# A change to a kernel

A Trainium2 kernel in raw Bass. Each change is traced through the code before it is run; then its result is given, and at the end why.

## The inputs

From the reference program:

~~~python
D_MODEL = 1024
BATCH = 1
SEQ = 256
DEPTH = 2
D_CONV_A = 512
CONV_A_WIDTH = 3
D_CONV_B = 512
CONV_B_WIDTH = 31
N_HEADS = 16
HEAD_DIM = 64
D_ATTN = N_HEADS * HEAD_DIM
BLOCK_Q = 128
N_GROUPS = 4
EXPERTS_PER_GROUP = 8
N_EXPERTS = N_GROUPS * EXPERTS_PER_GROUP
TOP_K = 2
D_EXPERT = 512
ROW_CHUNK = 256
LN_EPS = 1e-5
DEEPNORM_ALPHA = (2 * DEPTH) ** 0.25
DEEPNORM_BETA = (8 * DEPTH) ** -0.25
N_EVEN = (DEPTH + 1) // 2
N_ODD = DEPTH // 2
D_IN_EVEN = 3 * D_CONV_A + 2 * D_CONV_B
D_MIX_EVEN = D_CONV_A + D_CONV_B
RMS_EPS = 1e-6
ROPE_THETA = 500000.0
SSD_HEAD_DIM = 64
SSD_D_INNER = D_MODEL
SSD_HEADS = SSD_D_INNER // SSD_HEAD_DIM
SSD_GROUPS = 4
SSD_D_STATE = 128
SSD_CONV = 4
SSD_CHUNK = 256
SSD_CONV_DIM = SSD_D_INNER + 2 * SSD_GROUPS * SSD_D_STATE
DIL_PAIRS = ((128, 1), (512, 4), (2048, 16))
DIL_HEAD_DIM = 64
DIL_HEADS_PER_GROUP = 8
DIL_HEADS = DIL_HEADS_PER_GROUP * len(DIL_PAIRS)
DIL_QKV = DIL_HEADS * DIL_HEAD_DIM
MOBA_HEAD_DIM = 64
def setup_inputs(seed=0):
    out = dict(first_inputs(seed))
    for name, value in second_inputs(seed + 1).items():
        if name != "x":
            out[name + "_2"] = value
    return out
def setup_inputs(seed=0):
    import zlib
    import numpy as np
    out = dict(_drawn_inputs(seed))
    spreads = {}
    factors = {'even_conv_b_bias': 3.97,
     'even_norm_b_b': 7.411,
     'router_group_b': 8.0,
     'router_expert_b': 6.291,
     'even_conv_b_2': 6.188,
     'even_q_norm_2': 8.0,
     'even_k_norm_2': 8.0,
     'odd_norm_w_2': 5.751,
     'odd_q_norm_2': 8.0,
     'odd_k_norm_2': 8.0}
    for name, (base, spread) in spreads.items():
        noise = np.random.default_rng([zlib.crc32(name.encode()), seed]).standard_normal(out[name].shape)
        drawn = base * np.exp(spread * noise) if base else spread * noise
        out[name] = jnp.asarray(drawn.astype(out[name].dtype))
    for name, factor in factors.items():
        out[name] = (out[name] * factor).astype(out[name].dtype)
    return out
~~~

## The kernel

This version passes the check below. Parts that the changes do not touch are left out, as marked.

~~~python
from contextlib import ExitStack
import numpy as np
import concourse.bass as bass
from concourse import mybir
F32 = mybir.dt.float32
I32 = mybir.dt.int32
ALU = mybir.AluOpType
ACT = mybir.ActivationFunctionType
AX = mybir.AxisListType.X
P = 128
TOK = 256
D = 1024
KT = D // P
ALPHA = 4 ** 0.25
# ... lines 15 to 24 stand in the diff
HEAD_COLS = 384
# ... lines 26 to 32 stand in the diff
TURN = {name: n for n, name in enumerate(TURNS)}
def layout(items):
    at, out = 0, {}
    for name, n in items:
# ... lines 37 to 39 left out
CONST, CONST_WORDS = layout([
    ("ident", P), ("alpha", P), ("upto", P), ("ones", P), ("before", P), ("from_on", P),
    ("mean", P), ("iota", SLOTS), ("rev8", 8), ("rev4", 4), ("stick_mul", HEAD_COLS),
    ("stick_add", HEAD_COLS), ("ssd_add", HEAD_COLS), ("att_add", 4 * HEAD_COLS),
    ("cos", 16), ("sin", 16)])
PARAM, PARAM_WORDS = layout([
    ("conv_a", 4 * CONV_A), ("conv_b", 4 * CONV_B), ("conv_bb", 4), ("norm_g", 4), ("norm_b", 4),
    ("router_w", 2 * KT * 36), ("router_b", 72), ("dt_w", KT * 16), ("conv2_w", 64),
    ("conv2_b", 16), ("norm4", 8), ("norm5", 8), ("ssd_norm", 8), ("dt_b", 16), ("a_log", 16),
    ("d_skip", 16), ("qk4", 128), ("qk5", 128)])
def constants():
# ... lines 51 to 57 left out
    put("ident", row == col)
# ... lines 59 to 64 left out
    put("iota", np.broadcast_to(np.arange(SLOTS), (P, SLOTS)))
    put("rev8", np.broadcast_to(8 - np.arange(8), (P, 8)))
    put("rev4", np.broadcast_to(4 - np.arange(4), (P, 4)))
# ... lines 68 to 88 left out
def build(nc, a, out, first=0, last=5):
    on = range(first, last + 1)
# ... lines 91 to 98 left out
    with ctx:
# ... lines 100 to 102 left out
        def sem(name):
            if name not in sems:
                sems[name] = ctx.enter_context(nc.semaphore(name))
            return sems[name]
        ring = sb("ring", RING * SLOT_WORDS)
# ... lines 108 to 110 left out
        xT_w = sb("xT", KT * TOK)
        ln_w = sb("ln_rows", 2 * D)
        arena = sb("arena", ARENA)
        ps = ctx.enter_context(nc.psum_tensor("ps", [P, 8, 512], F32))
        def bank(b):
            return ps[:, b, :]
        def C(name):
            return con[:, CONST[name][0]:CONST[name][1]]
        def Q(name):
            return par[:, PARAM[name][0]:PARAM[name][1]]
        class Region:
            def __init__(self, at=0, whole=None, size=ARENA):
                self.at, self.whole, self.size = at, arena if whole is None else whole, size
            def __call__(self, words, pattern=None, **dims):
# ... lines 125 to 127 left out
                return v.rearrange(pattern, **dims) if pattern else v
        ident, ones = C("ident"), C("ones")
        x = x_w[:, :].rearrange("p (t c) -> p t c", t=2)
        xT = xT_w[:, :].rearrange("p (k t) -> p k t", k=KT)
        lnr = ln_w[:, :].rearrange("p (r c) -> p r c", r=2)
        slot8 = [ring[:, s * SLOT_WORDS:(s + 1) * SLOT_WORDS].rearrange("p (k n) -> p k n", k=8)
                 for s in range(RING)]
        slot4 = [ring[:, s * SLOT_WORDS:(s + 1) * SLOT_WORDS].rearrange("p (k n) -> p k n", k=4)
                 for s in range(RING)]
        sm = Region(whole=sb("small", 640), size=640)
        stats = sm(24, "p (t n s) -> p t n s", t=2, n=2)
        mv = sm(4, "p (t s) -> p t s", t=2)
        rstd = sm(2, "p (t s) -> p t s", t=2)
        lg = sm(72, "p (t n) -> p t n", t=2)
        gm = sm(2, "p (t n) -> p t n", t=2)
        ge = sm(8, "p (t n) -> p t n", t=2)
        gate = sm(2, "p (t n) -> p t n", t=2)
        g1h = sm(8, "p (t n) -> p t n", t=2)
        tie4 = sm(8, "p (t n) -> p t n", t=2)
        picked = sm(64, "p (t g j) -> p t g j", t=2, g=4)
        el = sm(16, "p (t n) -> p t n", t=2)
        tie8 = sm(16, "p (t n) -> p t n", t=2)
        top = sm(4, "p (n t o) -> p n t o", n=2, t=2)
        one_hot = sm(32, "p (n t j) -> p n t j", n=2, t=2)
        dexp = sm(2, "p (t n) -> p t n", t=2)
        w12 = sm(4, "p (n t o) -> p n t o", n=2, t=2)
        s8 = sm(16, "p (t n) -> p t n", t=2)
# ... lines 155 to 161 stand in the diff
        cnt_i = sb("cnt_i", 1, I32)
        root_w = sb("root_w", 3 * TOK)
        x_in = sem("x_in")
        const_in = sem("const_in")
        ln_in = sem("ln_in")
        w_in = [sem(f"w_in{s}") for s in range(RING)]
        chunk_done = sem("chunk_done")
# ... lines 169 to 172 left out
        def arrive(eng, g):
            eng.wait_ge(w_in[g % RING], 16 * (g // RING + 1))
        def wait_x(eng, stage):
            if stage == first:
                eng.wait_ge(x_in, 16)
            else:
                eng.wait_ge(x_ready, stage - first)
        class Steps:
            def __init__(self, eng, name):
                self.eng, self.sem, self.n = eng, sem(name), 0
# ... lines 183 to 185 left out
            def settle(self):
                if self.n:
                    self.eng.wait_ge(self.sem, self.n)
            def settle_but(self, n):
                self.eng.wait_ge(self.sem, self.n - n)
# ... lines 191 to 194 left out
        cv_mixT = r(KT * TOK, "p (k t) -> p k t", k=KT)
# ... lines 196 to 198 left out
        cv_sq = r(4 * TOK, "p (m t) -> p m t", m=4)
        cv_a = r(3 * 4 * TOK, "p (c m t) -> p c m t", c=3, m=4)
        cv_apad = r(4 * (TOK + CONV_A - 1), "p (m t) -> p m t", m=4)
# ... lines 202 to 213 stand in the diff
        sk_qk = r(2 * KT * TOK, "p (k t) -> p k t", k=2 * KT)
        sk_v = r(2 * D, "p (t c) -> p t c", t=2)
        sk_az = r(2 * HEAD_COLS, "p (b c) -> p b c", b=2)
# ... lines 217 to 243 left out
        at_qkT = r(KT * TOK, "p (k t) -> p k t", k=KT)
# ... lines 245 to 253 left out
        def stat(n0, n, **dims):
            return at_stat[:, n0:n0 + n].rearrange(
                "p (g t h) -> p g t h" if "g" in dims else "p (t h) -> p t h", **dims)
# ... lines 257 to 271 left out
        up_v = a["expert_w_up"].rearrange("l e (k p) n -> l e p k n", p=P)
        down_v = a["expert_w_down"].rearrange("l e (k p) n -> l e p k n", p=P)
# ... lines 274 to 294 left out
        def _(sp):
            sp.dma_start(x, a["x"][0].rearrange("(t p) c -> p t c", p=P)).then_inc(x_in, 16)
            def load(g, wide, src):
                if g >= RING:
# ... lines 299 to 334 stand in the diff
                else:
                    for n, (wide, src) in enumerate(streamed(stage)):
                        load(base[stage] + n, wide, src)
            sp.wait_ge(x_ready, len(on))
            sp.dma_start(out_v, x).then_inc(sem("out_stored"), 16)
            sp.wait_ge(sem("out_stored"), 16)
        @block.gpsimd
        def _(pool):
            pool.wait_ge(const_in, 32)
            for n, stage in enumerate(on):
                if stage <= MOE1:
# ... lines 346 to 348 left out
                    for k, v in enumerate((a[f"ln_{kind}_g"], a[f"ln_{kind}_b"])):
                        pool.dma_start(lnr[:, k, :], v[stage // 2:stage // 2 + 1, :]
                                       .broadcast_to([P, D])).then_inc(ln_in, 16)
                if stage == STICK:
                    for h in range(SB_HEADS):
# ... lines 354 to 356 left out
                        pool.tensor_tensor(sk_spm[:, h % 2, :], sk_sp[:, h % 2, :],
                                           C("stick_mul"), ALU.mult).then_inc(sem("sk_spm"), 1)
        @block.tensor
        def _(pe):
            def transposes(name, src):
                for b in range(4):
                    t, kk = b // 2, b % 2
                    for j in range(4):
                        k = 4 * kk + j
                        ins = pe.transpose(bank(b)[:, j * P:(j + 1) * P],
                                           src[:, t, k * P:(k + 1) * P], ident)
# ... lines 368 to 370 left out
            def channels(g, b0):
                arrive(pe, g)
                w = slot8[g % RING]
                for m in range(4):
                    o = ps[:, b0 + m // 2, (m % 2) * TOK:(m % 2 + 1) * TOK]
                    for k in range(KT):
                        ins = pe.matmul(o, w[:, k, m * P:(m + 1) * P], xT[:, k, :],
                                        start=(k == 0), stop=(k == KT - 1))
                ins.then_inc(chunk_done, 1)
            def tokens(g, b0):
# ... lines 381 to 386 left out
                ins.then_inc(chunk_done, 1)
# ... lines 388 to 392 left out
            def output(g0, n_chunks, mixT, scale):
                residual(scale)
                for c in range(n_chunks):
                    arrive(pe, g0 + c)
                    w = slot4[(g0 + c) % RING]
                    for t in range(2):
                        for n in range(2):
                            for k in range(4):
                                ins = pe.matmul(
                                    bank(2 * t + n), mixT[:, 4 * c + k, t * P:(t + 1) * P],
                                    w[:, k, n * 512:(n + 1) * 512], start=False,
                                    stop=(c == n_chunks - 1 and k == 3), skip_group_check=True)
                    ins.then_inc(chunk_done, 1)
            def conv_mixers():
# ... lines 407 to 419 left out
                for m in range(4):
                    ins = pe.matmul(ps[:, 0, 0:TOK], C("mean"), cv_g[:, m, :],
# ... lines 422 to 424 left out
                for m in range(4):
                    ins = pe.matmul(ps[:, 1, 0:TOK], C("mean"), cv_sq[:, m, :],
# ... lines 427 to 430 left out
                output(g + 5, 2, cv_mixT, C("alpha"))
            def moe_round(tag, rnd, first_g, chunk, arrived):
                def s(name):
                    return sem(f"{tag}_{name}")
                def gather(half):
                    for k in range(4):
                        for t in range(2):
                            kk = 4 * half + k
                            ins = pe.matmul(ps[:, 6 + half, k * P:(k + 1) * P],
                                            x[:, t, kk * P:(kk + 1) * P],
# ... lines 441 to 486 stand in the diff
                                            yg[:, n * 512:(n + 1) * 512], start=False,
                                            stop=False, skip_group_check=True)
                    ins.then_inc(s("scattered"), 1)
            def experts(stage, layer):
# ... lines 491 to 493 left out
                rw = Q("router_w").rearrange("p (l k n) -> p l k n", l=2, k=KT)
                for t in range(2):
                    for k in range(KT):
                        ins = pe.matmul(ps[:, 4, t * 36:(t + 1) * 36], xT[:, k, t * P:(t + 1) * P],
                                        rw[:, layer, k, :], start=(k == 0), stop=(k == KT - 1))
                ins.then_inc(sem("logits"), 1)
                residual(C("alpha"))
                pe.wait_ge(sem("chosen"), layer_no(stage))
                pe.matmul(ps[:, 5, 0:32], C("before"), s32[:, 0, :], start=True, stop=True)
                pe.matmul(ps[:, 5, 32:64], ones, s32[:, 0, :], start=True, stop=False)
                pe.matmul(ps[:, 5, 32:64], C("before"), s32[:, 1, :], start=False, stop=True)
                pe.matmul(ps[:, 5, 64:96], ones, s32[:, 0, :], start=True, stop=False)
                pe.matmul(ps[:, 5, 64:96], ones, s32[:, 1, :], start=False, stop=True)\
                    .then_inc(sem("ranked"), 1)
# ... lines 508 to 524 stand in the diff
                transposes("x2", x)
                wait_T("x2")
                for c in range(4):
                    if c >= 2:
# ... lines 529 to 534 left out
                def z(h):
# ... lines 536 to 539 left out
                    k = sk_qk[p0:p0 + 64, KT + h // 2, :]
# ... lines 541 to 543 left out
                def later(h):
                    pe.wait_ge(sem("sk_spm"), h + 1)
                    b, m = 2 + h % 2, sk_spm[:, h % 2, :]
                    pe.matmul(ps[:, b, 0:TOK], C("from_on"), m[:, 0:TOK], start=True, stop=False,
                              skip_group_check=True)
                    pe.matmul(ps[:, b, P:TOK], ones, m[:, TOK:HEAD_COLS], start=False, stop=True,
                              skip_group_check=True)
                    pe.matmul(ps[:, b, TOK:HEAD_COLS], C("from_on"), m[:, TOK:HEAD_COLS],
                              start=True, stop=True).then_inc(sem("sk_later"), 1)
                def mix(h):
# ... lines 554 to 557 left out
                    pe.matmul(ps[p0:p0 + 64, b, 0:TOK], sk_v[:, 0, h * 64:(h + 1) * 64],
                              w[:, 0:TOK], start=True, stop=False, skip_group_check=True)
                    pe.matmul(ps[p0:p0 + 64, b, P:TOK], sk_v[:, 1, h * 64:(h + 1) * 64],
                              w[:, TOK:HEAD_COLS], start=False, stop=True,
                              skip_group_check=True).then_inc(sem("sk_o"), 1)
# ... lines 563 to 569 left out
                pe.wait_ge(sem("sk_oT"), KT)
# ... lines 571 to 626 left out
            def ssd_dilated():
# ... lines 628 to 669 left out
                def run_sum(h):
# ... lines 671 to 673 left out
                    pe.matmul(o, av[:, 0, h:h + 1].broadcast_to([P, P]),
                              con[:, CONST["upto"][0]:CONST["ones"][1]], start=True, stop=False,
                              skip_group_check=True)
                    pe.matmul(ps[:, 4 + h % 2, P:TOK], av[:, 1, h:h + 1].broadcast_to([P, P]),
                              C("upto"), start=False, stop=True,
                              skip_group_check=True).then_inc(sem("ss_sum"), 1)
# ... lines 680 to 707 left out
            def block_attention():
# ... lines 709 to 726 left out
                output(g + 8, 2, mixT12, ident)
# ... lines 728 to 733 left out
        def _(act):
            step = Steps(act, "act_step")
            roots = [0]
            def move_T(name, dst, scale=1.0):
                for b in (0, 2):
                    act.wait_ge(transposed, 4 * turn[name] + b + 1)
                    act.activation(dst[:, 0:4, (b // 2) * P:(b // 2 + 1) * P],
                                   bank(b).rearrange("p (k c) -> p k c", k=4), ACT.Copy,
                                   scale=scale).then_inc(moved_T, 1)
            def done(g):
                act.wait_ge(chunk_done, g + 1)
# ... lines 745 to 752 left out
            def conv_mixers():
# ... lines 754 to 758 left out
                for c in range(3):
                    done(g + 2 + c)
                    act.activation(cv_a[:, c].rearrange("p (b m) t -> p b (m t)", b=2),
                                   two_banks(4 + 2 * (c % 2)), ACT.Copy)\
# ... lines 763 to 765 left out
                for m in range(4):
                    act.activation(cv_mixT[:, 4 + m, :], cv_g[:, m, :], ACT.Silu,
                                   bias=Q("norm_b")[:, m:m + 1], scale=Q("norm_g")[:, m:m + 1])\
                        .then_inc(sem("cv_mixed"), 1)
                root(2)
# ... lines 771 to 792 stand in the diff
                act.activation(ge, ge_m, ACT.Exp).then_inc(sem("g_exp"), 1)
                act.wait_ge(sem("gap"), layer_no(stage))
                act.activation(dexp[:, :, 0], gap, ACT.Exp).then_inc(sem("d_exp"), 1)
                moe_round(f"m{layer}", 0, chunk_done, base[stage])
# ... lines 797 to 805 stand in the diff
                move_T("x2", xT)
                for c in range(4):
                    done(g + c)
                    act.activation(sk_qk[:, 4 * c:4 * c + 4].rearrange("p (b m) t -> p b (m t)", b=2),
                                   two_banks(4 + 2 * (c % 2)), ACT.Copy,
                                   scale=0.125 if c < 2 else 1.0).then_inc(sem("sk_qk"), 1)
                for c in range(2):
                    done(g + 4 + c)
                    act.activation(sk_v[:, :, c * 512:(c + 1) * 512], two_banks(4 + 2 * c),
                                   ACT.Copy).then_inc(sem("sk_v"), 1)
# ... lines 816 to 831 left out
                def move_o(pr):
                    act.wait_ge(sem("sk_o"), 2 * pr + 2)
                    act.activation(sk_mixT[:, pr, :], ps[:, 4 + pr % 2, 0:TOK], ACT.Copy)\
# ... lines 835 to 843 left out
            def attention(grp, g, lse):
                def squares(n, b):
                    act.wait_ge(chunk_done, n + 1)
# ... lines 847 to 851 left out
                act.wait_ge(chunk_done, g + 2)
                act.activation(at_v, two_banks(2), ACT.Copy).then_inc(sem("at_v"), 1)
# ... lines 854 to 888 left out
            def ssd_dilated():
# ... lines 890 to 897 left out
                for c in range(4):
                    done(g + c)
                    for m in range(4):
                        src = ps[:, 4 + 2 * (c % 2) + m // 2, (m % 2) * TOK:(m % 2 + 1) * TOK]
# ... lines 902 to 908 left out
                for m in range(16):
                    act.wait_ge(sem("ss_conv"), m + 1)
                    act.activation(xa[:, m, :], xa[:, m, :], ACT.Silu).then_inc(sem("ss_silu"), 1)
                for c in range(2):
                    done(g + 4 + c)
                    act.activation(ss_z[:, :, c * 512:(c + 1) * 512], two_banks(4 + 2 * c),
                                   ACT.Silu).then_inc(sem("ss_z"), 1)
# ... lines 916 to 938 left out
            def block_attention():
# ... lines 940 to 943 left out
                for c in range(2):
                    done(g + 6 + c)
                    act.activation(at_g5[:, :, c * 512:(c + 1) * 512], two_banks(4 - 2 * c),
                                   ACT.Silu).then_inc(sem("at_g"), 1)
# ... lines 948 to 955 left out
        def _(dve):
# ... lines 957 to 973 left out
            def inv_root(o, i, scale, eps):
                n = int(np.prod(o.shape[1:]))
                dims = {2: "p (a) -> p a", 3: "p (a b) -> p a b"}[len(o.shape)]
# ... lines 977 to 1004 left out
            def taps(src, dst, w, n, bias=None):
                for k in range(n):
                    for m in range(4):
# ... lines 1008 to 1016 left out
                        else:
                            ins = dve.tensor_scalar(dst[:, m, :], src[:, m, 0:TOK],
                                                    w[:, m * n:m * n + 1], None, mul)
                        step.add(ins)
            def conv_mixers():
# ... lines 1022 to 1025 left out
                dve.wait_ge(chunk_done, g + 2)
# ... lines 1027 to 1035 left out
                dve.sem_inc(sem("cv_convolved"), 1)
# ... lines 1037 to 1043 left out
                step.run(dve.tensor_tensor(
                    cv_g, cv_g, ps[:, 0:1, 0:TOK].broadcast_to([P, 4, TOK]), sub))
# ... lines 1046 to 1048 left out
                dve.tensor_tensor(cv_g, cv_g, cv_rstd.unsqueeze(1).broadcast_to([P, 4, TOK]), mul)\
                    .then_inc(sem("cv_normed"), 1)
                dve.wait_ge(chunk_done, g + 7)
                layer_norm(CONV)
            def first_max(values, n, rev, vmax, one):
                tie = (tie4 if n == 4 else tie8)
                rv = rev.unsqueeze(1).broadcast_to([P, 2, n])
                step.run(dve.tensor_reduce(vmax, values, AX, ALU.max))
                step.run(dve.tensor_tensor(tie, values, vmax.unsqueeze(2).broadcast_to([P, 2, n]),
                                           eq))
                step.run(dve.tensor_tensor(tie, tie, rv, mul))
                step.run(dve.tensor_reduce(gidx, tie, AX, ALU.max))
                step.run(dve.tensor_tensor(one, rv, gidx.unsqueeze(2).broadcast_to([P, 2, n]), eq))
# ... lines 1062 to 1095 stand in the diff
                dve.wait_ge(sem("logits"), no)
                rb = Q("router_b")[:, 36 * layer:36 * layer + 36]
                step.run(dve.tensor_tensor(lg, ps[:, 4, 0:72].rearrange("p (t n) -> p t n", t=2),
                                           rb.unsqueeze(1).broadcast_to([P, 2, 36]), add))
                gmax = gm[:, :, 0]
                first_max(lg[:, :, 0:4], 4, C("rev4"), gmax, g1h)
                dve.tensor_tensor(ge_m, lg[:, :, 0:4], gm.broadcast_to([P, 2, 4]), sub)\
                    .then_inc(sem("shifted"), 1)
                step.run(dve.tensor_tensor(
                    picked, lg[:, :, 4:36].rearrange("p t (g j) -> p t g j", g=4),
                    g1h.unsqueeze(3).broadcast_to([P, 2, 4, 8]), mul))
                step.run(dve.tensor_reduce(el, picked.rearrange("p t g j -> p t j g"), AX, add))
                first_max(el, 8, C("rev8"), top[:, 0, :, 0], one_hot[:, 0])
                step.run(dve.scalar_tensor_tensor(el, one_hot[:, 0], -3e38, el, mul, add))
                first_max(el, 8, C("rev8"), top[:, 1, :, 0], one_hot[:, 1])
# ... lines 1111 to 1113 left out
                four = [P, 2, 4, 8]
                def spread(o, i):
                    return dve.tensor_tensor(o.rearrange("p t (g j) -> p t g j", g=4),
                                             g1h.unsqueeze(3).broadcast_to(four),
                                             i.unsqueeze(2).broadcast_to(four), mul)
# ... lines 1119 to 1127 left out
                step.run(dve.tensor_tensor(w8, one_hot[:, 0], w12[:, 0].broadcast_to([P, 2, 8]),
                                           mul))
                step.run(dve.tensor_tensor(tie8, one_hot[:, 1], w12[:, 1].broadcast_to([P, 2, 8]),
                                           mul))
                step.run(dve.tensor_tensor(w8, w8, tie8, add))
                step.run(spread(wt32, w8))
                step.run(dve.memset(rankm, -1.0))
                dve.wait_ge(sem("ranked"), no)
                step.run(dve.scalar_tensor_tensor(
                    rankm[:, :, 0:32], ps[:, 5, 0:64].rearrange("p (t n) -> p t n", t=2), 1.0,
                    s32, add, mul))
                step.run(dve.tensor_scalar(rankm[:, :, 0:32], rankm[:, :, 0:32], -1.0, None, add))
                step.run(dve.tensor_reduce(cnt_f, ps[:, 5, 64:96], AX, ALU.max))
                dve.tensor_copy(cnt_i[:, :], cnt_f).then_inc(sem(f"m{layer}_counted"), 1)
                moe_round(f"m{layer}", 0, chunk_done, base[stage])
# ... lines 1143 to 1157 stand in the diff
                move_T("x2", xT)
                def soft(h):
                    dve.wait_ge(sem("sk_l"), h + 1)
# ... lines 1161 to 1165 left out
                def logs(h):
# ... lines 1167 to 1172 left out
                    dve.scalar_tensor_tensor(sk_arg[:, h % 2, :], sk_d[:, h % 2, :], 0.0,
                                             C("stick_add"), ALU.min, add)\
# ... lines 1175 to 1180 left out
                dve.wait_ge(chunk_done, g + 8)
                layer_norm(STICK)
            def rms_norm(no):
                dve.wait_ge(sem("h_sq"), 2 * no)
                inv_root(rstd[:, :, 0], mv[:, :, 0], 1.0 / D, RMS_EPS)
                dve.tensor_tensor(at_h, x, rstd.broadcast_to([P, 2, D]), mul)\
                    .then_inc(sem("h_ready"), 1)
            def attention(grp, out_g, gains, mask, lse):
# ... lines 1189 to 1193 left out
                for w, b in ((0, 4), (1, 6)):
                    v = at_qk[:, :, 512 * w:512 * w + 512].rearrange("p t (h d) -> p t h d", d=64)
                    step.run(dve.tensor_tensor(
                        v, two_banks(b).rearrange("p t (h d) -> p t h d", d=64),
                        at_ss[:, :, 8 * w:8 * w + 8].unsqueeze(3).broadcast_to(heads), mul))
                    gain = gains[:, 64 * w:64 * w + 64].unsqueeze(1).unsqueeze(1)
                    step.run(dve.tensor_tensor(v, v, gain.broadcast_to(heads), mul))
# ... lines 1201 to 1210 left out
                dve.sem_inc(sem("at_qk"), 1)
# ... lines 1212 to 1250 left out
            def ssd_dilated():
# ... lines 1252 to 1284 left out
                for u in range(4):
                    dve.wait_ge(sem("ss_turned"), u + 1)
                    dve.tensor_copy(ss_x[:, u // 2, (u % 2) * 512:(u % 2 + 1) * 512],
                                    bank(2 + u % 2)).then_inc(sem("ss_x"), 1)
# ... lines 1289 to 1300 left out
                dve.sem_inc(sem("ss_xdt"), 1)
# ... lines 1302 to 1366 left out
            def finish(chunks):
                dve.wait_ge(chunk_done, chunks)
                dve.tensor_copy(x.rearrange("p t (n c) -> p (t n) c", n=2), ps[:, 0:4, :])\
                    .then_inc(x_ready, 1)
            def block_attention():
# ... lines 1372 to 1384 left out
                dve.sem_inc(sem("at_gated"), 1)
# ... lines 1386 to 1445 left out
~~~

## The check

Each version is built for the chip and then run in the instruction-level simulator with its race detector on. The run must end, and the outputs must be finite and agree with the reference within bounds. A version can fail by a data race, a semaphore race, a deadlock, NaN or inf, wrong values, a read of memory that it has not written, or a refusal by the build. The simulator fills memory that was never written with NaN and refuses most reads of bytes that still belong to an earlier tile.

## Change 1, to the kernel above

~~~diff
--- before.py
+++ after.py
@@ -15,10 +15,12 @@
 LN_EPS, RMS_EPS = 1e-5, 1e-6
 NEG = -1e30
 EXPERTS, GROUPS, PER_GROUP = 32, 4, 8
-PAIRS = EXPERTS // 2
-SLOTS = 64
+QUAD = 4
+QUADS = EXPERTS // QUAD
+SLOTS = P // QUAD
 ROUNDS = TOK // SLOTS
 FFN = 512
+QUAD_CHUNKS = 3 * QUAD
 SB_HEADS = 16
 SSD_HEADS = 16
 CONV_A, CONV_B = 3, 31
@@ -26,7 +28,7 @@
 RING = 6
 SLOT_WORDS = 4096
 ARENA = 15800
-STAGE_CHUNKS = [7, 6 * PAIRS, 8, 6 * PAIRS, 19, 10]
+STAGE_CHUNKS = [7, QUAD_CHUNKS * QUADS, 8, QUAD_CHUNKS * QUADS, 19, 10]
 BASE = [sum(STAGE_CHUNKS[:n]) for n in range(len(STAGE_CHUNKS))]
 CONV, MOE0, STICK, MOE1, SSD, MOBA = range(6)
 TURNS = ["x0", "x1", "x2", "x3", "h4", "y4", "qk0", "qk1", "qk2", "h5", "qk3", "qk4"]
@@ -155,7 +157,7 @@
         w8 = sm(16, "p (t n) -> p t n", t=2)
         s32 = sm(64, "p (t n) -> p t n", t=2)
         wt32 = sm(64, "p (t n) -> p t n", t=2)
-        rankm = sm(68, "p (t n) -> p t n", t=2)
+        rankm = sm(72, "p (t n) -> p t n", t=2)
         cnt_f = sm(1)
         ge_m = sm(8, "p (t n) -> p t n", t=2)
         gap, gidx = sm(2), sm(2)
@@ -202,12 +204,13 @@
         cv_y = r(4 * TOK, "p (m t) -> p m t", m=4)
         cv_rstd = r(TOK)
         r = Region()
-        pick = r(2 * 2 * SLOTS, "p (t e s) -> p t e s", t=2, e=2)
-        pick_w = r(2 * 2 * SLOTS, "p (t e s) -> p t e s", t=2, e=2)
+        pick = r(2 * P, "p (t e s) -> p t e s", t=2, e=QUAD)
+        pick_w = r(2 * P, "p (t e s) -> p t e s", t=2, e=QUAD)
         back = r(TOK)
         xg = r(KT * P, "p (k s) -> p k s", k=KT)
-        sg = r(2 * 4 * SLOTS, "p (e c) -> p e c", e=2)
-        hid = r(4 * P, "p (k s) -> p k s", k=4)
+        sg = r(2 * P, "p (b c) -> p b c", b=2)
+        hid = r(2 * P, "p (b c) -> p b c", b=2)
+        hidT = r(QUAD * P, "p (e c) -> p e c", e=QUAD)
         yg = r(D)
         r = Region()
         sk_mixT = r(KT * TOK, "p (k t) -> p k t", k=KT)
@@ -299,36 +302,35 @@
                     sp.wait_ge(chunk_done, g - RING + 1)
                 dst = (slot8 if wide == 8 else slot4)[g % RING]
                 sp.dma_start(dst, src).then_inc(w_in[g % RING], 16)
-            def expert_chunk(layer, pair, j):
-                if j < 4:
-                    return 8, up_v[layer, 2 * pair + j // 2, :, :, (j % 2) * FFN:(j % 2 + 1) * FFN]
-                return 4, down_v[layer, 2 * pair + j - 4]
+            def expert_chunk(layer, quad, j):
+                if j < 2 * QUAD:
+                    return up_v[layer, quad * QUAD + j // 2, :, 4 * (j % 2):4 * (j % 2) + 4, :]
+                return down_v[layer, quad * QUAD + (j - 2 * QUAD)]
             def experts(stage, layer):
                 b0 = base[stage]
-                for j in range(6):
-                    load(b0 + j, *expert_chunk(layer, 0, j))
-                with sp.Fori(1, PAIRS) as i:
-                    for j in range(6):
+                for j in range(QUAD_CHUNKS):
+                    load(b0 + j, 4, expert_chunk(layer, 0, j))
+                with sp.Fori(1, QUADS) as i:
+                    for j in range(QUAD_CHUNKS):
                         g = b0 + j
-                        sp.wait_ge(chunk_done, i * 6 + (g - RING + 1))
-                        wide, src = expert_chunk(layer, i, j)
-                        sp.dma_start((slot8 if wide == 8 else slot4)[g % RING], src)\
+                        sp.wait_ge(chunk_done, i * QUAD_CHUNKS + (g - RING + 1))
+                        sp.dma_start(slot4[g % RING], expert_chunk(layer, i, j))\
                             .then_inc(w_in[g % RING], 16)
                 sp.wait_ge(sem(f"m{layer}_counted"), 1)
                 n = sp.value_load(cnt_i[0:1, :], min_val=0, max_val=TOK)
+                more_chunk = sem(f"m{layer}_more_chunk")
                 with sp.If(n > SLOTS):
-                    sp.wait_ge(chunk_done, b0 + 6 * PAIRS)
-                    def pair(i):
-                        for j in range(6):
-                            wide, src = expert_chunk(layer, i, j)
-                            sp.dma_start((slot8 if wide == 8 else slot4)[(b0 + j) % RING], src)\
-                                .then_inc(sem(f"m{layer}_more_in"), 16)
-                    pair(0)
-                    for rnd in range(ROUNDS - 1):
-                        with sp.Fori(0 if rnd else 1, PAIRS) as i:
-                            sp.wait_ge(sem(f"m{layer}_more_scattered"), i + rnd * PAIRS)
-                            pair(i)
-                    sp.wait_ge(sem(f"m{layer}_more_scattered"), (ROUNDS - 1) * PAIRS)
+                    sp.wait_ge(chunk_done, b0 + QUAD_CHUNKS * QUADS)
+                    with sp.Fori(0, ROUNDS - 1) as rnd:
+                        with sp.If(n - rnd * SLOTS > SLOTS):
+                            with sp.Fori(0, QUADS) as i:
+                                for j in range(QUAD_CHUNKS):
+                                    if j % RING == 0:
+                                        sp.wait_ge(more_chunk, rnd * (QUAD_CHUNKS * QUADS)
+                                                   + i * QUAD_CHUNKS + (j + 1))
+                                    sp.dma_start(slot4[(b0 + j) % RING], expert_chunk(layer, i, j))\
+                                        .then_inc(sem(f"m{layer}_more_in"), 16)
+                    sp.wait_ge(sem(f"m{layer}_more_over"), 1)
             for stage in on:
                 if stage in (MOE0, MOE1):
                     experts(stage, stage // 2)
@@ -441,46 +443,63 @@
                                             pick[:, t].rearrange("p e s -> p (e s)"),
                                             start=(t == 0), stop=(t == 1))
                     ins.then_inc(s("gathered"), 1)
-                n1, n2 = (PAIRS + 1) * rnd, PAIRS * rnd
+                n1, n2 = rnd * (QUADS + 1), rnd * QUADS
                 pe.wait_ge(s("picked"), n1 + 1)
                 gather(1)
                 gather(0)
-                with pe.Fori(0, PAIRS) as i:
-                    pe.wait_ge(s("xg_moved"), i * 2 + (2 * n1 + 2))
-                    for e in range(2):
+                with pe.Fori(0, QUADS) as i:
+                    def up(e):
+                        if e >= 2:
+                            pe.wait_ge(s("hidden_turned"), i * QUAD + (n2 * QUAD + e - 1))
                         for half in range(2):
                             j = 2 * e + half
                             arrived(pe, i, j)
-                            w = slot8[(first_g + j) % RING]
-                            for m in range(4):
-                                c = (4 * half + m) * SLOTS
-                                for k in range(KT):
-                                    ins = pe.matmul(ps[:, 4 + e, c:c + SLOTS],
-                                                    w[:, k, m * P:(m + 1) * P],
-                                                    xg[:, k, e * SLOTS:(e + 1) * SLOTS],
-                                                    start=(k == 0), stop=(k == KT - 1))
+                            w = slot4[(first_g + j) % RING]
+                            for k in range(4):
+                                for q in range(QUAD):
+                                    ins = pe.matmul(
+                                        ps[q * SLOTS:(q + 1) * SLOTS, 4 + e % 2, 0:TOK]
+                                        .rearrange("p (g n) -> p g n", g=2),
+                                        xg[:, 4 * half + k, e * SLOTS:(e + 1) * SLOTS],
+                                        w[:, k, :].rearrange("p (g n) -> p g n", g=2)
+                                        [:, :, q * P:(q + 1) * P],
+                                        start=(j % 2 == 0 and k == 0), stop=(j % 2 == 1 and k == 3),
+                                        skip_group_check=True)
                             ins.then_inc(chunk, 1)
+                    def turn_hidden(e):
+                        pe.wait_ge(s("hidden"), i * QUAD + (n2 * QUAD + e + 1))
+                        pe.transpose(ps[:, 4 + e % 2, 0:P], hid[:, e % 2, :],
+                                     ident).then_inc(s("turning"), 1)
+                    pe.wait_ge(s("xg_moved"), i * 2 + (n1 * 2 + 2))
+                    for e in range(QUAD):
+                        up(e)
+                        if e:
+                            turn_hidden(e - 1)
                     pe.wait_ge(s("weighted"), i + (n2 + 1))
+                    pe.wait_ge(s("hidden_turned"), i * QUAD + (n2 * QUAD + QUAD - 1))
                     for t in range(2):
-                        ins = pe.transpose(ps[:, 6, t * P:(t + 1) * P],
+                        ins = pe.transpose(ps[:, 4, t * P:(t + 1) * P],
                                            pick_w[:, t].rearrange("p e s -> p (e s)"), ident)
                     ins.then_inc(s("turned"), 1)
                     pe.wait_ge(s("picked"), i + (n1 + 2))
                     gather(1)
-                    pe.wait_ge(s("back_moved"), i + (n2 + 1))
                     gather(0)
-                    pe.wait_ge(s("hidden"), i * 2 + (2 * n2 + 2))
-                    for e in range(2):
-                        arrived(pe, i, 4 + e)
-                        w = slot4[(first_g + 4 + e) % RING]
+                    turn_hidden(QUAD - 1)
+                    pe.wait_ge(s("xg_moved"), i * 2 + (n1 * 2 + 4))
+                    pe.wait_ge(s("hidden_turned"), i * QUAD + (n2 * QUAD + QUAD))
+                    for e in range(QUAD):
+                        arrived(pe, i, 2 * QUAD + e)
+                        w = slot4[(first_g + 2 * QUAD + e) % RING]
                         for n in range(2):
                             for k in range(4):
-                                ins = pe.matmul(ps[e * SLOTS:(e + 1) * SLOTS, 4 + n, :],
-                                                hid[:, k, e * SLOTS:(e + 1) * SLOTS],
+                                ins = pe.matmul(ps[e * SLOTS:(e + 1) * SLOTS, 6 + n, :],
+                                                hidT[:, e, k * SLOTS:(k + 1) * SLOTS],
                                                 w[:, k, n * 512:(n + 1) * 512],
-                                                start=(k == 0), stop=(k == 3))
+                                                start=(k == 0), stop=(k == 3),
+                                                skip_group_check=True)
                         ins.then_inc(chunk, 1)
-                    pe.wait_ge(s("yg_moved"), i * 2 + (2 * n2 + 2))
+                    pe.wait_ge(s("yg_moved"), i * 2 + (n2 * 2 + 2))
+                    pe.wait_ge(s("back_moved"), i + (n2 + 1))
                     for t in range(2):
                         for n in range(2):
                             ins = pe.matmul(bank(2 * t + n), back[:, t * P:(t + 1) * P],
@@ -508,17 +527,22 @@
                 b0 = base[stage]
                 def arrived(eng, i, j):
                     g = b0 + j
-                    eng.wait_ge(w_in[g % RING], i * 16 + 16 * (g // RING + 1))
+                    eng.wait_ge(w_in[g % RING], i * (16 * QUAD_CHUNKS // RING)
+                                + 16 * (g // RING + 1))
                 moe_round(f"m{layer}", 0, b0, chunk_done, arrived)
                 pe.wait_ge(sem(f"m{layer}_counted"), 1)
                 n = pe.value_load(cnt_i[0:1, :], min_val=0, max_val=TOK)
                 with pe.If(n > SLOTS):
-                    for rnd in range(ROUNDS - 1):
-                        def more(eng, i, j):
-                            if j == 0:
-                                eng.wait_ge(sem(f"m{layer}_more_in"),
-                                            i * 96 + 96 * (rnd * PAIRS + 1))
-                        moe_round(f"m{layer}_more", rnd, b0, sem(f"m{layer}_more_chunk"), more)
+                    pe.sem_inc(sem(f"m{layer}_more_chunk"), 1)
+                    with pe.Fori(0, ROUNDS - 1) as rnd:
+                        with pe.If(n - rnd * SLOTS > SLOTS):
+                            def more(eng, i, j):
+                                if j % RING == 0:
+                                    eng.wait_ge(sem(f"m{layer}_more_in"),
+                                                rnd * (16 * QUAD_CHUNKS * QUADS)
+                                                + i * (16 * QUAD_CHUNKS) + 16 * (j + RING))
+                            moe_round(f"m{layer}_more", rnd, b0, sem(f"m{layer}_more_chunk"), more)
+                    pe.sem_inc(sem(f"m{layer}_more_over"), 1)
             def stick_breaking():
                 g = base[STICK]
                 wait_x(pe, STICK)
@@ -771,22 +795,29 @@
             def moe_round(tag, rnd, chunk, first_chunk):
                 def s(name):
                     return sem(f"{tag}_{name}")
-                n1, n2 = (PAIRS + 1) * rnd, PAIRS * rnd
+                n1, n2 = rnd * (QUADS + 1), rnd * QUADS
                 def move_xg(count):
                     act.wait_ge(s("gathered"), count)
                     act.activation(xg[:, 4:8, :], ps[:, 7, :].rearrange("p (k s) -> p k s", k=4),
                                    ACT.Copy).then_inc(s("xg_moved"), 1)
-                move_xg(2 * n1 + 1)
-                with act.Fori(0, PAIRS) as i:
-                    for e in range(2):
-                        act.wait_ge(chunk, i * 6 + (first_chunk + 2 * e + 2))
-                        act.activation(sg[:, e, :], ps[:, 4 + e, 0:4 * SLOTS], ACT.Silu)\
-                            .then_inc(s("silu"), 1)
+                move_xg(n1 * 2 + 1)
+                with act.Fori(0, QUADS) as i:
+                    def move_hidden(e):
+                        act.wait_ge(s("turning"), i * QUAD + (n2 * QUAD + e + 1))
+                        act.activation(hidT[:, e, :], ps[:, 4 + e % 2, 0:P],
+                                       ACT.Copy).then_inc(s("hidden_turned"), 1)
+                    for e in range(QUAD):
+                        act.wait_ge(chunk, i * QUAD_CHUNKS + (first_chunk + 2 * e + 2))
+                        act.activation(sg[:, e % 2, :], ps[:, 4 + e % 2, 0:P],
+                                       ACT.Silu).then_inc(s("silu"), 1)
+                        if e:
+                            move_hidden(e - 1)
                     act.wait_ge(s("turned"), i + (n2 + 1))
-                    act.activation(back, ps[:, 6, 0:TOK], ACT.Copy).then_inc(s("back_moved"), 1)
-                    move_xg(i * 2 + (2 * n1 + 3))
-                    act.wait_ge(chunk, i * 6 + (first_chunk + 6))
-                    act.activation(yg[:, 0:512], bank(4), ACT.Copy).then_inc(s("yg_moved"), 1)
+                    act.activation(back, ps[:, 4, 0:TOK], ACT.Copy).then_inc(s("back_moved"), 1)
+                    move_xg(i * 2 + (n1 * 2 + 3))
+                    move_hidden(QUAD - 1)
+                    act.wait_ge(chunk, i * QUAD_CHUNKS + (first_chunk + QUAD_CHUNKS))
+                    act.activation(yg[:, 0:512], bank(6), ACT.Copy).then_inc(s("yg_moved"), 1)
             def experts(stage, layer):
                 move_T(f"x{stage}", xT)
                 act.wait_ge(sem("shifted"), layer_no(stage))
@@ -797,9 +828,10 @@
                 act.wait_ge(sem(f"m{layer}_counted"), 1)
                 n = act.value_load(cnt_i[0:1, :], min_val=0, max_val=TOK)
                 with act.If(n > SLOTS):
-                    for rnd in range(ROUNDS - 1):
-                        moe_round(f"m{layer}_more", rnd, sem(f"m{layer}_more_chunk"),
-                                  6 * PAIRS * rnd)
+                    with act.Fori(0, ROUNDS - 1) as rnd:
+                        with act.If(n - rnd * SLOTS > SLOTS):
+                            moe_round(f"m{layer}_more", rnd, sem(f"m{layer}_more_chunk"),
+                                      rnd * (QUAD_CHUNKS * QUADS) + 1)
                 root(2)
             def stick_breaking():
                 g = base[STICK]
@@ -1062,34 +1094,34 @@
             def moe_round(tag, rnd, chunk, first_chunk):
                 def s(name):
                     return sem(f"{tag}_{name}")
-                n1, n2 = (PAIRS + 1) * rnd, PAIRS * rnd
-                places = C("iota").unsqueeze(1).unsqueeze(1).broadcast_to([P, 2, 2, SLOTS])
-                def choose(pair2):
-                    rk = rankm[:, :, pair2].unsqueeze(3).broadcast_to([P, 2, 2, SLOTS])
+                n1, n2 = rnd * (QUADS + 1), rnd * QUADS
+                dims = [P, 2, QUAD, SLOTS]
+                places = C("iota").unsqueeze(1).unsqueeze(1).broadcast_to(dims)
+                def choose(four):
+                    rk = rankm[:, :, four].unsqueeze(3).broadcast_to(dims)
                     dve.tensor_tensor(pick, places, rk, eq).then_inc(s("picked"), 1)
                 def move_xg(count):
                     dve.wait_ge(s("gathered"), count)
                     dve.tensor_copy(xg[:, 0:4, :], ps[:, 6, :].rearrange("p (k s) -> p k s", k=4))\
                         .then_inc(s("xg_moved"), 1)
-                choose(slice(0, 2))
-                move_xg(2 * n1 + 2)
-                with dve.Fori(0, PAIRS) as i:
-                    dve.wait_ge(s("gathered"), i * 2 + (2 * n1 + 2))
-                    wt = wt32[:, :, bass.ds(i * 2, 2)].unsqueeze(3)\
-                        .broadcast_to([P, 2, 2, SLOTS])
+                choose(slice(0, QUAD))
+                move_xg(n1 * 2 + 2)
+                with dve.Fori(0, QUADS) as i:
+                    dve.wait_ge(s("gathered"), i * 2 + (n1 * 2 + 2))
+                    wt = wt32[:, :, bass.ds(i * QUAD, QUAD)].unsqueeze(3).broadcast_to(dims)
                     dve.tensor_tensor(pick_w, pick, wt, mul).then_inc(s("weighted"), 1)
                     dve.wait_ge(s("weighted"), i + (n2 + 1))
-                    choose(bass.ds(i * 2 + 2, 2))
-                    for e in range(2):
-                        dve.wait_ge(s("silu"), i * 2 + (2 * n2 + e + 1))
-                        dve.tensor_tensor(hid[:, :, e * SLOTS:(e + 1) * SLOTS],
-                                          sg[:, e].rearrange("p (k s) -> p k s", k=4),
-                                          ps[:, 4 + e, 4 * SLOTS:].rearrange(
-                                              "p (k s) -> p k s", k=4), mul)\
+                    choose(bass.ds(i * QUAD + QUAD, QUAD))
+                    for e in range(QUAD):
+                        dve.wait_ge(s("silu"), i * QUAD + (n2 * QUAD + e + 1))
+                        if e >= 2:
+                            dve.wait_ge(s("turning"), i * QUAD + (n2 * QUAD + e - 1))
+                        dve.tensor_tensor(hid[:, e % 2, :], sg[:, e % 2, :],
+                                          ps[:, 4 + e % 2, P:TOK], mul)\
                             .then_inc(s("hidden"), 1)
-                    move_xg(i * 2 + (2 * n1 + 4))
-                    dve.wait_ge(chunk, i * 6 + (first_chunk + 6))
-                    dve.tensor_copy(yg[:, 512:], bank(5)).then_inc(s("yg_moved"), 1)
+                    move_xg(i * 2 + (n1 * 2 + 4))
+                    dve.wait_ge(chunk, i * QUAD_CHUNKS + (first_chunk + QUAD_CHUNKS))
+                    dve.tensor_copy(yg[:, 512:], bank(7)).then_inc(s("yg_moved"), 1)
             def experts(stage, layer):
                 no = layer_no(stage)
                 move_T(f"x{stage}", xT)
@@ -1143,15 +1175,18 @@
                 dve.wait_ge(sem(f"m{layer}_counted"), 1)
                 n = dve.value_load(cnt_i[0:1, :], min_val=0, max_val=TOK)
                 with dve.If(n > SLOTS):
-                    dve.wait_ge(sem(f"m{layer}_scattered"), PAIRS)
-                    for rnd in range(ROUNDS - 1):
-                        dve.tensor_scalar(rankm, rankm, -float(SLOTS), None, add)\
-                            .then_inc(sem(f"m{layer}_more_lowered"), 1)
-                        dve.wait_ge(sem(f"m{layer}_more_lowered"), rnd + 1)
-                        moe_round(f"m{layer}_more", rnd, sem(f"m{layer}_more_chunk"),
-                                  6 * PAIRS * rnd)
-                    dve.wait_ge(sem(f"m{layer}_more_scattered"), PAIRS * (ROUNDS - 1))
-                dve.wait_ge(sem(f"m{layer}_scattered"), PAIRS)
+                    dve.wait_ge(sem(f"m{layer}_scattered"), QUADS)
+                    dve.tensor_scalar(rankm, rankm, -float(SLOTS), None, add)\
+                        .then_inc(sem(f"m{layer}_more_lowered"), 1)
+                    with dve.Fori(0, ROUNDS - 1) as rnd:
+                        with dve.If(n - rnd * SLOTS > SLOTS):
+                            dve.wait_ge(sem(f"m{layer}_more_lowered"), rnd + 1)
+                            moe_round(f"m{layer}_more", rnd, sem(f"m{layer}_more_chunk"),
+                                      rnd * (QUAD_CHUNKS * QUADS) + 1)
+                            dve.wait_ge(sem(f"m{layer}_more_scattered"), rnd * QUADS + QUADS)
+                            dve.tensor_scalar(rankm, rankm, -float(SLOTS), None, add)\
+                                .then_inc(sem(f"m{layer}_more_lowered"), 1)
+                dve.wait_ge(sem(f"m{layer}_scattered"), QUADS)
                 layer_norm(stage)
             def stick_breaking():
                 g = base[STICK]
~~~

### Trace

1. The hunks, in order.
 - Constants: `QUAD`=4, `QUADS`=8, `SLOTS`=32, `ROUNDS`=8, `QUAD_CHUNKS`=12. `STAGE_CHUNKS` keeps 96 per MoE stage. `iota` narrows to 32 columns.
 - `rankm` grows from 68 to 72 words.
 - Arena: `pick`, `pick_w`, `sg` and `hid` are reshaped, and `hidT` is new.
 - SP: every expert chunk is now `slot4`. The extra rounds become `Fori`+`If`, paced by `more_chunk` and closed by `more_over`.
 - PE round: four experts, `up`/`turn_hidden` in banks 4/5, `turned` in bank 4, gathers and down products in banks 6/7.
 - PE `experts`: a new `w_in` formula, `more`, and two `sem_inc`.
 - ACT round: adds `move_hidden`; `back` comes from bank 4, `yg` from bank 6.
 - DVE round: choice by four, waits on `turning`, `yg` from bank 7, lowering inside the loop.

2. Sizes. The MoE arena is 256+256+256+1024+256+256+512+1024 = 3840 words of 15800. The printed allocations in `small` up to `gidx` come to 513 of 640 words. `rankm` viewed with t=2 has 36 columns; the last choice is `bass.ds(i * QUAD + QUAD, QUAD)` at i=7, columns 32..35, in bounds. `dve.memset(rankm, -1.0)` fills them, so they match no place.

3. Is the arithmetic layout still right? An up chunk is 4 k-blocks by 1024 columns = 4096 words, one slot. Viewed `(g n)`, g=0 is the gate half and g=1 the up half. Matmul q takes hidden channels q*128..q*128+127 of both halves into partitions 32q..32q+31, columns 0:256. `hid` therefore holds (q,s) by n. Its transpose is n by (q,s), and `hidT[:, e, k*SLOTS:(k+1)*SLOTS]` is channel block k. `down_v` splits rows as `(k p)`, the same order. Down output lies on partitions 32e+s, equal to the (e s) order of `back`. Half 0 uses xg blocks 0..3 and half 1 blocks 4..7, matching `4 * (j % 2)`. The values agree.

4. Accumulation bits. Four column groups are open at once in bank 4 or 5. Does one start clear another? The Trainium skill's PSUM page gives the zero region as the bank by the 32-partition quadrants written. Each q owns one quadrant, and its first matmul (j even, k=0) covers both g parts in one instruction. No clearing crosses groups. Down outputs also take one quadrant per e. All contractions use 128 rows, so there are no differing row tiles; starts 0/32/64/96 are the column positions the TensorE page lists.

5. Banks 4/5, trip i=0. PE: up0 (b4), up1 (b5), turn0 after hidden≥1 (b4), up2 after hidden_turned≥1, turn1 after hidden≥2 (b5), up3 after hidden_turned≥2, turn2 after hidden≥3 (b4). ACT: silu0, silu1, move0, silu2, move1, silu3, move2. DVE reads b4 only after silu, so ACT and DVE never share the bank. turn0 overwrites b4 only after DVE's product. `turned` writes b4 after hidden_turned≥3, which is move2. turn3 writes b5 after hidden≥4. Trip i=1: up0 needs b4 free of ACT's `back` read; `pe.wait_ge(s("back_moved"), i + (n2 + 1))` before the scatter closes it. up1 needs move3 finished: hidden_turned≥4 was awaited before the down products.

6. Banks 6/7. Gathers of trip i need the previous `yg` reads finished: yg_moved≥2i was awaited in trip i-1. Down products need the gathers copied: xg_moved ≥ 2i+4. `xg` is overwritten only after the gathers, which follow every up matmul in PE order, and the TensorE page states matmuls complete in order. At i=7 the gather is of the padding columns and is still copied; counts per round are picked 9, gathered 18, xg_moved 18, as `n1 = rnd * (QUADS + 1)` requires.

7. Double buffers. Does silu2 overwrite `sg[:,0]` before DVE reads it? silu2 waits for up2's chunk; up2 followed turn0, which waited hidden≥1. silu3 follows turn1, which waited hidden≥2. hid2 waits turning≥1 and hid3 turning≥2. In the next trip hid0 waits silu 5, which ACT issues after move3 with turning≥4. `hidT` block 0 is rewritten after the next turn0, behind the previous down matmuls. `back`, `yg` and `pick_w` follow the same PE order through `turned`, `chunk` and `gathered`.

8. Cycle check. Before `turned` PE needs move2, which ACT performs before waiting on `turned`. ACT then waits gathered 2i+3, issued without further ACT help, and then turning 4, after hidden 4, which DVE gives before its own move_xg. PE's xg_moved wait follows turn3. No cycle.

9. Streaming. b0=7, i=1, j=0: SP waits chunk_done 12+2=14; the slot's previous chunk is index 13, done at 14. Each slot gets two loads per trip, so `16 * QUAD_CHUNKS // RING` = 32 per i is right. At i=7, j=11: g=18, slot 0, wait 224+64=288; global chunk 102 is slot 0's 18th load, 18*16=288. This agrees.

10. Extra rounds. PE raises `more_chunk` by one, so the count is 1 plus chunks consumed. SP at j=0 and 6 waits 96rnd+12i+j+1, meaning all earlier chunks consumed, and sends six DMAs into six distinct slots. PE waits 1536rnd+192i+16(j+6), exactly every load issued so far, so no intermediate count passes. For rnd=6, i=7, j=6 it is 9216+1344+192 = 10752 = 672*16. ACT and DVE carry the same +1 through `first_chunk`.

11. `pe.sem_inc(sem(f"m{layer}_more_over"), 1)` is a sequencer increment, and the PSUM page warns that such an increment can precede completion of matmuls. Can SP overwrite a slot still read? The last ring readers are the down matmuls; their chunk increment releases ACT and DVE, whose yg_moved PE awaited before the scatter and hence before `sem_inc`. Only scatters can be in flight, and they read `back` and `yg`. Closed. The first `sem_inc` could also run early, but SP has already waited `chunk_done` for all 96.

12. Lowering. Each round waits more_lowered rnd+1 before `choose`; the next lowering waits more_scattered rnd*8+8, by which time PE has consumed the last `picked`. The trailing lowering has no wait of its own before the next layer's memset of `rankm`, but it is on the same FIFO engine with a whole stage between; a weak doubt. `layer_norm` sees banks 0..3 after the last executed round's scatter.

13. `n - rnd * SLOTS > SLOTS` becomes negative: n=50, rnd=2 gives -14. Signed, it is false and rounds stop contiguously. Unsigned, round 2 would run after a skipped round and DVE would wait for more_lowered 3 with only 2 given. The Trainium skill does not say how the comparison is lowered, and no printed line shows an unsigned one. Eight rounds of 32 cover a count of 256.

14. Weighing. No certain fault was found. The riskiest new access is the reuse of bank 4 for transposes and `back`, closed by the `hidden_turned` and `back_moved` waits. What remains is the negative comparison and the unawaited last lowering, neither shown to fail. The forecast is a pass.

Verdict before the run: it passes the check (chance of passing: 77 in 100).

### Result

The version passed the check.

## Why change 1 passed

A near version failed with a data race:

~~~text
RaceCondition: Single-core race (core 0)
READ(ring) without proper synchronization with prior op WRITE(ring) that updates w_in1 to 64, but this READ only waited on w_in1 >= 48. The prior op is SDMA packets on HWDGE queue of SP (qSPDynamicHW) engines 0,1,2,3,4,5,6,7,8,9,10,11,12,13,14,15 (#20 on engine 0).
Prior Instruction I-101 :  SP DMACopy out=[dt.float32@ring_set+4096:[[24576, 128], [1024, 4], [1, 1024]], R64[SP_bcreg0_lo:SP_bcreg0_hi]] in=[dt.float32@in_expert_w_up_set:R[SP_tmp_99][[1024, 128], [131072, 4], [1, 1024]], R64[SP_bcreg0_lo:SP_bcreg0_hi]] queue=qSPDynamicHW mode=Copy oob_is_err=True cce_op=AluOpType.bypass single_packet=False ant_dge_precooked=True  update:S[w_in1]+=16
[cut]
~~~

From that version to this one (the hunks that bear on the fault; 4 others are left out):

~~~diff
--- before.py
+++ after.py
@@ -529,9 +528,11 @@
                 def arrived(eng, i, j):
                     g = b0 + j
-                    eng.wait_ge(w_in[g % RING], i * 16 + 16 * (g // RING + 1))
+                    eng.wait_ge(w_in[g % RING], i * (16 * QUAD_CHUNKS // RING)
+                                + 16 * (g // RING + 1))
                 moe_round(f"m{layer}", 0, b0, chunk_done, arrived)
                 pe.wait_ge(sem(f"m{layer}_counted"), 1)
                 n = pe.value_load(cnt_i[0:1, :], min_val=0, max_val=TOK)
                 with pe.If(n > SLOTS):
+                    pe.sem_inc(sem(f"m{layer}_more_chunk"), 1)
                     with pe.Fori(0, ROUNDS - 1) as rnd:
                         with pe.If(n - rnd * SLOTS > SLOTS):
~~~

The place most easily broken is the main round's weight wait. The old loop streamed 6 chunks per trip through 6 slots, one load per slot, so `i * 16` was exact. A trip now streams 12 chunks, two loads per slot. `i * (16 * QUAD_CHUNKS // RING)` gives 32 per trip.

Recount for the first MoE stage, b0 = 7. Slot 1 receives chunks 1, 7, 13 and 19, which bring `w_in1` to 16, 32, 48 and 64. Chunk 19 is i = 1, j = 0, and the passing line waits 32 + 32 = 64.

The near version kept `i * 16 + 16 * (g // RING + 1)`, giving 16 + 32 = 48. That value is reached when chunk 13 lands, so PE could read slot 1 while chunk 19 was still arriving. The message says exactly this: the write I-101, to `ring_set+4096` from `in_expert_w_up_set`, updates `w_in1` to 64, and the read waited for 48. The message does not name the reader; it is likely the matmul of `up(0)` in trip 1.

The deciding rule is in the DMA skill page and the message: a DMA's data has landed once its own full increment has arrived, and a wait that an earlier load of the slot already meets does not show it. The other printed edit, the `pe.sem_inc` for the extra rounds, is not needed to explain this message; its separate effect is not run, and four hunks of the near diff are not printed.

The trace in hindsight. The forecast was right. Step 9 decided it: "32 per i is right", with 288 for slot 0's 18th load, which recounts correctly; the same formula gives 64 where the near version waited for 48. Steps 5 to 8 close the bank and buffer reuse, and step 10's 10752 = 672 * 16 holds. The pass raises no objection to step 12's lowering in the simulated run, and the `step.run` calls ahead of the next layer's memset wait on increments of later instructions of the same engine, which cover it. Step 13's negative comparison rests on unseen lowering; the pass settles it only if the tested count exceeded `SLOTS`, which is not printed. The doubt about the comparison is not settled for a chip.

To carry over. When a change alters how many chunks one loop trip streams through a fixed ring, recompute the per-trip step of every slot's semaphore wait, and test it at the first looped trip against the load that fills that slot.
